# A change to a kernel

A Trainium2 kernel in Tile. Each change is traced through the code before it is run; then its result is given, and at the end why.

## The reference

~~~python
import jax, jax.numpy as jnp
from jax import lax
import numpy as np
D_MODEL = 2048
BATCH = 1
SEQ = 256
DEPTH = 2
CTX_LEN = 256
GRID_W = 64
D_MIX = D_MODEL
HEAD_DIM = 128
ATTN_W = D_MIX // 2
N_HEADS = ATTN_W // HEAD_DIM
N_KV_HEADS = 2
GQA_GROUP = N_HEADS // N_KV_HEADS
KV_W = N_KV_HEADS * HEAD_DIM
POOL_W = D_MIX // 4
POOL_WINDOWS = (2, 4, 8, 16)
POOL_GROUPS = len(POOL_WINDOWS)
POOL_GC = POOL_W // POOL_GROUPS
FOURIER_W = D_MIX - ATTN_W - POOL_W
FOURIER_GROUPS = 4
FOURIER_GC = FOURIER_W // FOURIER_GROUPS
OFF_Q = 0
OFF_K = OFF_Q + ATTN_W
OFF_V = OFF_K + KV_W
OFF_POOL = OFF_V + KV_W
OFF_FOURIER = OFF_POOL + POOL_W
OFF_GATE = OFF_FOURIER + FOURIER_W
IN_W = OFF_GATE + D_MIX
Q_BLOCK = 128
ROPE_THETA = 10000.0
AXIS_ROT = HEAD_DIM // 2
EPS = 1e-6
kernel_name = "hybrid_gqa_pool_fourier_prefix_dit"
def rmsnorm(x, g):
    xf = x.astype(jnp.float32)
    y = xf * lax.rsqrt(jnp.mean(xf * xf, axis=-1, keepdims=True) + EPS)
    return (y * g.astype(jnp.float32)).astype(x.dtype)
def axial_rope_tables(n):
    rows_count = n // GRID_W
    row = jnp.broadcast_to(jnp.arange(rows_count, dtype=jnp.float32)[:, None], (rows_count, GRID_W)).reshape(-1)
    col = jnp.broadcast_to(jnp.arange(GRID_W, dtype=jnp.float32)[None, :], (rows_count, GRID_W)).reshape(-1)
    inv = ROPE_THETA ** (-jnp.arange(0, AXIS_ROT, 2, dtype=jnp.float32) / AXIS_ROT)
    ang = jnp.stack([row[:, None] * inv, col[:, None] * inv], axis=1)
    return jnp.cos(ang), jnp.sin(ang)
def apply_axial_rope(x, cos, sin):
    B, N, H, _ = x.shape
    xr = x.astype(jnp.float32).reshape(B, N, H, 2, 2, AXIS_ROT // 2)
    x1, x2 = xr[..., 0, :], xr[..., 1, :]
    c = cos[None, :, None]
    s = sin[None, :, None]
    out = jnp.stack([x1 * c - x2 * s, x2 * c + x1 * s], axis=-2)
    return out.reshape(B, N, H, HEAD_DIM).astype(x.dtype)
def attend(qg, keys, vals):
    s = jnp.einsum('bqkgd,bskd->bkgqs', qg, keys, preferred_element_type=jnp.float32) * (HEAD_DIM ** -0.5)
    p = jax.nn.softmax(s, axis=-1).astype(vals.dtype)
    return jnp.einsum('bkgqs,bskd->bqkgd', p, vals)
def latent_attention(q, k, v, kc, vc):
    B, N = q.shape[:2]
    keys = jnp.concatenate([kc, k], axis=1)
    vals = jnp.concatenate([vc, v], axis=1)
    nb = N // Q_BLOCK
    qb = q.reshape(B, nb, Q_BLOCK, N_KV_HEADS, GQA_GROUP, HEAD_DIM).transpose(1, 0, 2, 3, 4, 5)
    o = lax.map(lambda qi: attend(qi, keys, vals), qb)
    return o.transpose(1, 0, 2, 3, 4, 5).reshape(B, N, ATTN_W)
def context_attention(qc, kc, vc):
    B, C = qc.shape[:2]
    qg = qc.reshape(B, C, N_KV_HEADS, GQA_GROUP, HEAD_DIM)
    return attend(qg, kc, vc).reshape(B, C, ATTN_W)
def multiscale_pool(u, pool_w, pool_scale):
    B, N, _ = u.shape
    uf = u.astype(jnp.float32).reshape(B, N, POOL_GROUPS, POOL_GC)
    cs = jnp.concatenate([jnp.zeros((B, 1, POOL_GROUPS, POOL_GC), jnp.float32), jnp.cumsum(uf, axis=1)], axis=1)
    t = jnp.arange(N, dtype=jnp.int32)
    outs = []
    for gi, win in enumerate(POOL_WINDOWS):
        lo = jnp.clip(t - win // 2, 0, N - 1)
        hi = jnp.clip(t + (win - win // 2) - 1, 0, N - 1)
        cnt = (hi - lo + 1).astype(jnp.float32)
        csg = cs[:, :, gi]
        win_sum = jnp.take(csg, hi + 1, axis=1) - jnp.take(csg, lo, axis=1)
        outs.append(win_sum / cnt[None, :, None] - uf[:, :, gi])
    pooled = jnp.stack(outs, axis=2).astype(u.dtype)
    y = jnp.einsum('bngc,gcd->bngd', pooled, pool_w).reshape(B, N, POOL_W)
    return y * pool_scale
def fourier_mix(u, fourier_w):
    B, N, _ = u.shape
    uf = u.astype(jnp.float32).reshape(B, N, FOURIER_GROUPS, FOURIER_GC)
    f = jnp.fft.fft2(uf, axes=(1, 3), norm='ortho').real.astype(u.dtype)
    return jnp.einsum('bngc,gcd->bngd', f, fourier_w).reshape(B, N, FOURIER_W)
def split_proj(p):
    return (p[..., OFF_Q:OFF_K], p[..., OFF_K:OFF_V], p[..., OFF_V:OFF_POOL],
            p[..., OFF_POOL:OFF_FOURIER], p[..., OFF_FOURIER:OFF_GATE], p[..., OFF_GATE:])
def merge_branches(att, u_pool, u_four, g, pool_w, pool_scale, fourier_w, w_out):
    mixed = jnp.concatenate([att, multiscale_pool(u_pool, pool_w, pool_scale), fourier_mix(u_four, fourier_w)], axis=-1)
    return (mixed * jax.nn.silu(g)) @ w_out
def setup_inputs(seed: int = 0) -> dict:
    key = jax.random.key(seed)
    ks = jax.random.split(key, 20)
    f32 = jnp.float32
    nrm = lambda k, shape: jax.random.normal(k, shape, f32)
    return {
        "x": nrm(ks[0], (BATCH, SEQ, D_MODEL)),
        "c": nrm(ks[1], (BATCH, D_MODEL)),
        "ctx": nrm(ks[2], (BATCH, CTX_LEN, D_MODEL)),
        "c_ctx": nrm(ks[3], (D_MODEL,)),
        "ada_w": nrm(ks[4], (DEPTH, D_MODEL, 3 * D_MODEL)) * (0.5 * D_MODEL ** -0.5),
        "ada_b": nrm(ks[5], (DEPTH, 3 * D_MODEL)) * 0.01,
        "norm_g": 1.0 + 0.02 * nrm(ks[6], (DEPTH, D_MODEL)),
        "w_in": nrm(ks[7], (DEPTH, D_MODEL, IN_W)) * (D_MODEL ** -0.5),
        "q_norm_g": 1.0 + 0.02 * nrm(ks[8], (DEPTH, HEAD_DIM)),
        "k_norm_g": 1.0 + 0.02 * nrm(ks[9], (DEPTH, HEAD_DIM)),
        "pool_w": nrm(ks[10], (DEPTH, POOL_GROUPS, POOL_GC, POOL_GC)) * (POOL_GC ** -0.5),
        "pool_scale": 1.0 + 0.02 * nrm(ks[11], (DEPTH, POOL_W)),
        "fourier_w": nrm(ks[12], (DEPTH, FOURIER_GROUPS, FOURIER_GC, FOURIER_GC)) * (FOURIER_GC ** -0.5),
        "w_out": nrm(ks[13], (DEPTH, D_MIX, D_MODEL)) * (D_MIX ** -0.5),
        "final_norm_g": 1.0 + 0.02 * nrm(ks[14], (D_MODEL,)),
    }
def reference(x, c, ctx, c_ctx, ada_w, ada_b, norm_g, w_in, q_norm_g, k_norm_g,
              pool_w, pool_scale, fourier_w, w_out, final_norm_g):
    B, N, _ = x.shape
    C = ctx.shape[1]
    cos, sin = axial_rope_tables(N)
    xc = ctx
    for l in range(DEPTH):
        last = l == DEPTH - 1
        shift, scale, gate = jnp.split(jax.nn.silu(c) @ ada_w[l] + ada_b[l], 3, axis=-1)
        shift_c, scale_c, gate_c = jnp.split(jax.nn.silu(c_ctx) @ ada_w[l] + ada_b[l], 3, axis=-1)
        h = rmsnorm(x, norm_g[l]) * (1.0 + scale[:, None]) + shift[:, None]
        hc = rmsnorm(xc, norm_g[l]) * (1.0 + scale_c) + shift_c
        if last:
            pkv = hc @ w_in[l][:, OFF_K:OFF_POOL]
            kc, vc = pkv[..., :KV_W], pkv[..., KV_W:]
        else:
            qc, kc, vc, upc, ufc, gc = split_proj(hc @ w_in[l])
        kc = rmsnorm(kc.reshape(B, C, N_KV_HEADS, HEAD_DIM), k_norm_g[l])
        vc = vc.reshape(B, C, N_KV_HEADS, HEAD_DIM)
        q, k, v, up, uf, g = split_proj(h @ w_in[l])
        q = apply_axial_rope(rmsnorm(q.reshape(B, N, N_HEADS, HEAD_DIM), q_norm_g[l]), cos, sin)
        k = apply_axial_rope(rmsnorm(k.reshape(B, N, N_KV_HEADS, HEAD_DIM), k_norm_g[l]), cos, sin)
        v = v.reshape(B, N, N_KV_HEADS, HEAD_DIM)
        att = latent_attention(q, k, v, kc, vc)
        out = merge_branches(att, up, uf, g, pool_w[l], pool_scale[l], fourier_w[l], w_out[l])
        x_new = x + gate[:, None] * out
        if not last:
            qc = rmsnorm(qc.reshape(B, C, N_HEADS, HEAD_DIM), q_norm_g[l])
            attc = context_attention(qc, kc, vc)
            outc = merge_branches(attc, upc, ufc, gc, pool_w[l], pool_scale[l], fourier_w[l], w_out[l])
            xc = xc + gate_c * outc
        x = x_new
    return rmsnorm(x, final_norm_g)
_drawn_inputs = setup_inputs
def setup_inputs(seed=0):
    import zlib
    import numpy as np
    out = dict(_drawn_inputs(seed))
    spreads = {}
    factors = {'ctx': 5.366,
     'ada_b': 8.0,
     'norm_g': 8.0,
     'q_norm_g': 8.0,
     'k_norm_g': 8.0,
     'pool_scale': 8.0,
     'final_norm_g': 2.787}
    for name, (base, spread) in spreads.items():
        noise = np.random.default_rng([zlib.crc32(name.encode()), seed]).standard_normal(out[name].shape)
        drawn = base * np.exp(spread * noise) if base else spread * noise
        out[name] = __import__('jax').numpy.asarray(drawn.astype(out[name].dtype))
    for name, factor in factors.items():
        out[name] = (out[name] * factor).astype(out[name].dtype)
    return out
~~~

## The kernel

This version passes the check below. Parts that the changes do not touch are left out, as marked.

~~~python
import math
from contextlib import ExitStack
import numpy as np
import concourse.bacc as bacc
import concourse.bass as bass
import concourse.tile as tile
from concourse import mybir
from concourse._compat import with_exitstack
from concourse.bass_utils import run_bass_kernel_spmd
F32 = mybir.dt.float32
F32R = mybir.dt.float32r
I32 = mybir.dt.int32
BF16 = mybir.dt.bfloat16
AF = mybir.ActivationFunctionType
ALU = mybir.AluOpType
AX = mybir.AxisListType
P = 128
D = 2048
KT = D // P
N = 256
C = 256
T = N + C
# ... lines 23 to 29 stand in the diff
    ctx: ExitStack,
    tc: tile.TileContext,
    xT: bass.AP,
    vec: bass.AP,
    cb: bass.AP,
    ada0: bass.AP,
    adar: bass.AP,
    wb: bass.AP,
    wg: bass.AP,
    wo: bass.AP,
    wgs: bass.AP,
    gqk: bass.AP,
    pw: bass.AP,
    fw: bass.AP,
    rope: bass.AP,
    band: bass.AP,
    icnt: bass.AP,
    dft: bass.AP,
    cc: bass.AP,
    sel: bass.AP,
    ident: bass.AP,
    out: bass.AP,
):
    nc = tc.nc
    V, S, G, PE = nc.vector, nc.scalar, nc.gpsimd, nc.tensor
    const = ctx.enter_context(tc.tile_pool(name="const", bufs=1))
    hp = ctx.enter_context(tc.tile_pool(name="hp", bufs=1))
    ap_ = ctx.enter_context(tc.tile_pool(name="ap", bufs=1))
    wp = ctx.enter_context(tc.tile_pool(name="wp", bufs=3))
    t2p = ctx.enter_context(tc.tile_pool(name="t2p", bufs=9))
    sp = ctx.enter_context(tc.tile_pool(name="sp", bufs=4))
    mm = ctx.enter_context(tc.tile_pool(name="mm", bufs=4, space=bass.MemoryType.PSUM))
    sm = ctx.enter_context(tc.tile_pool(name="sm", bufs=4, space=bass.MemoryType.PSUM))
    late = {}
    count = [0]
    def name(s):
        count[0] += 1
        return f"{s}_{count[0]}"
    def t2(s, shape=(P, 512), dt=F32):
        return t2p.tile(list(shape), dt, tag="t2", name=name(s))
    def mmt():
        return mm.tile([P, 512], F32, tag="mm", name=name("mm"))
    def smt():
        return sm.tile([P, 512], F32, tag="sm", name=name("sm"))
    vt = const.tile([P, VW], F32, name="vt")
    nc.sync.dma_start(vt, vec)
    xk = []
    for g in range(4):
        a = ap_.tile([P, 4, T], F32, tag=f"A{g}", name=f"x0_{g}")
        nc.sync.dma_start(a, xT[:, 4 * g : 4 * g + 4])
        xk.append(a)
    idt = const.tile([P, P], F32, name="idt")
    nc.sync.dma_start(idt, ident)
    selt = const.tile([P, 2], F32, name="selt")
    nc.sync.dma_start(selt, sel)
    ones = const.tile([P, P], F32, name="ones")
    V.memset(ones, 1.0)
    epst = const.tile([P, 1], F32, name="epst")
    V.memset(epst, EPS)
    acc = const.tile([P, 64, 2, 2], F32, name="acc")
    V.memset(acc, 0.0)
    ab = [const.tile([P, 2, KT, 2], F32, name=f"ab{l}") for l in range(2)]
    gate = [const.tile([P, KT, 2], F32, name=f"gate{l}") for l in range(2)]
    adab = vt[:, VB : VB + 96]
    ng = vt[:, VG : VG + 32]
    fg = vt[:, VF : VF + 16]
    psc = vt[:, VS : VS + 8]
    def silu(dst, src, tmp):
        S.activation(tmp, src, AF.Tanh, scale=0.5)
# ... lines 99 to 113 stand in the diff
        for v in range(2):
            for j in range(4):
                t = t2("cbtmp")
                silu(cbt[:, v, 512 * j : 512 * j + 512], cbt[:, v, 512 * j : 512 * j + 512], t)
    def ada_units():
# ... lines 119 to 127 stand in the diff
                            junk, raw, 1.0, cbt[:, v, 1024 * h : 1024 * h + 1024],
                            op0=ALU.mult, op1=ALU.mult, accum_out=acc[:, u, h, v : v + 1],
                        )
# ... lines 131 to 143 stand in the diff
        V.tensor_add(dst, dst, adab[:, b0 : b0 + n].unsqueeze(2).to_broadcast([P, n, 2]))
    def scale_cols(dst, l):
        V.tensor_scalar(dst, dst, 1.0, None, op0=ALU.add)
        V.tensor_mul(dst, dst, ng[:, l * KT : (l + 1) * KT].unsqueeze(2).to_broadcast([P, KT, 2]))
    def rstd_row(ss, r):
        S.activation(r, ss, AF.Sqrt, bias=epst, scale=1.0 / D)
        V.reciprocal(r, r)
        return r
    def rsqrt_small(ss, n, final):
        v = sp.tile([P, n], F32, tag="nv", name=name("nv"))
        V.tensor_scalar(v, ss, 1.0 / P, EPS, op0=ALU.mult, op1=ALU.add)
        y = sp.tile([P, n], F32, tag="ny", name=name("ny"))
        t = sp.tile([P, n], F32, tag="nt", name=name("nt"))
        yi, vi = y.bitcast(I32), v.bitcast(I32)
        V.tensor_scalar(yi, vi, 1, None, op0=ALU.logical_shift_right)
        V.tensor_scalar(yi, yi, -1, 0x5F3759DF, op0=ALU.mult, op1=ALU.add)
        for i in range(3):
            f = final if i == 2 else 1.0
            V.scalar_tensor_tensor(t, v, -0.5 * f, y, op0=ALU.mult, op1=ALU.mult)
            V.tensor_mul(t, t, y)
            V.scalar_tensor_tensor(y, t, 1.5 * f, y, op0=ALU.add, op1=ALU.mult)
        return y
    class H:
        def __init__(self, nt, tag):
            self.hi = [hp.tile([P, nt], F32R, tag=f"hh{k}", name=name(tag + "h")) for k in range(KT)]
            self.lo = [hp.tile([P, nt], F32R, tag=f"hl{k}", name=name(tag + "l")) for k in range(KT)]
    def make_h(h, k, x, rstd, l, vs=(0, 1)):
        xn = t2("xn", (P, T))
        al = slice(vs[0] * N, vs[-1] * N + N)
        V.tensor_mul(xn[:, al], x[:, al], rstd[:, al])
        for v in vs:
            c = slice(v * N, v * N + N)
            V.tensor_scalar(xn[:, c], xn[:, c], ab[l][:, 1, k, v : v + 1], ab[l][:, 0, k, v : v + 1], op0=ALU.mult, op1=ALU.add)
        split(xn[:, al], h.hi[k][:, al], h.lo[k][:, al])
    def b_piece(h, accs, kk, hi, lo):
        for tt, a in enumerate(accs):
            c = slice(tt * P, tt * P + P)
            for j in range(2):
                k = 2 * kk + j
                PE.matmul(a, h.hi[k][:, c], hi[:, j], start=(k == 0), stop=False)
                PE.matmul(a, h.hi[k][:, c], lo[:, j], start=False, stop=False)
                PE.matmul(a, h.lo[k][:, c], hi[:, j], start=False, stop=(k == KT - 1))
    def b_chunk(l, ch, h, ntt, nfill):
        accs = [mmt() for _ in range(ntt)]
        for kk in range(8):
            hi, lo = wpiece(wb[l, ch, kk], (P, 2, 512))
            b_piece(h, accs, kk, hi, lo)
            fill(nfill)
        return accs
    def a_tile(w, h, order, nt, nfill):
        a = mmt()
        for half in range(2):
            hi, lo = wpiece(w[half], (P, 8, P))
            for j in range(8):
                k = order[half * 8 + j]
                st, en = half == 0 and j == 0, half == 1 and j == 7
                PE.matmul(a[:, :nt], hi[:, j], h.hi[k][:, :nt], start=st, stop=False)
                PE.matmul(a[:, :nt], hi[:, j], h.lo[k][:, :nt], start=False, stop=False)
                PE.matmul(a[:, :nt], lo[:, j], h.hi[k][:, :nt], start=False, stop=en)
            fill(nfill)
        return a
    def evac_tok(accs, ntt, ncol=512):
        hi = late["q8"].tile([P, 4, 512], F32R, tag="q8", name=name("uh"))
        lo = late["q8"].tile([P, 4, 512], F32R, tag="q8", name=name("ul"))
        for tt in range(ntt):
            split(accs[tt], hi[:, tt], lo[:, tt])
        return hi, lo
    def mm3(o, ah, al, bh, bl, start=True, stop=True):
        PE.matmul(o, ah, bh, start=start, stop=False)
        PE.matmul(o, ah, bl, start=False, stop=False)
        PE.matmul(o, al, bh, start=False, stop=stop)
    def pool_branch(l, u, mixed, off, nst):
        nt = nst * N
        pwt = t2("pw", (P, 4, P))
        nc.sync.dma_start(pwt, pw[l])
        for g in range(4):
# ... lines 220 to 237 left out
            for s in range(nst):
                V.scalar_tensor_tensor(
                    mixed[2][:, g, off + s * N : off + s * N + N], y[:, s * N : s * N + N], psc[:, l * 4 + g : l * 4 + g + 1], it,
                    op0=ALU.mult, op1=ALU.mult,
                )
    def f4(s, shape):
        return late["f4"].tile(list(shape), F32R, tag="f4", name=name(s))
    def fourier_branch(l, u, mixed, off, nst):
        nt = nst * N
        fwt = t2("fw", (P, 512))
        nc.sync.dma_start(fwt, fw[l])
        cct = t2("cct", (P, 2, P))
        nc.sync.dma_start(cct, cc)
        dr = wp.tile([P, 2, 512], F32, tag="raw", name=name("dft"))
        nc.sync.dma_start(dr, dft)
        dh, dl = f4("dh", (P, 2, 512)), f4("dl", (P, 2, 512))
        split(dr, dh, dl)
        fh, fl = f4("fh", (P, 2, 512)), f4("fl", (P, 2, 512))
        for i in range(2):
            f = smt()
            PE.matmul(f, cct[:, i], fwt, start=True, stop=True)
            fs = 1.0 / math.sqrt(N * P)
            S.activation(fh[:, i], f, AF.Copy, scale=fs)
            V.scalar_tensor_tensor(fl[:, i], f, fs, fh[:, i].bitcast(F32), op0=ALU.mult, op1=ALU.subtract)
        for g in range(4):
            c = slice(g * P, g * P + P)
            y = smt()
            for s in range(nst):
                z = smt()
                for mt in range(2):
                    mm3(z, u[0][:, 2 * s + mt, c], u[1][:, 2 * s + mt, c], dh[:, mt], dl[:, mt], mt == 0, mt == 1)
                zh, zl = t2("zh", (P, 512), F32R), t2("zl", (P, 512), F32R)
                split(z, zh, zl)
                for i in range(2):
                    ci = slice(i * N, i * N + N)
                    mm3(y[:, s * N : s * N + N], fh[:, i, c], fl[:, i, c], zh[:, ci], zl[:, ci], i == 0, i == 1)
            S.copy(mixed[3][:, g, off : off + nt], y[:, :nt])
    def rope_tables(l):
        gt = t2("gqk", (P, 4, P))
        nc.sync.dma_start(gt, gqk[l])
        rt = t2("rope", (P, 2, 2, P))
        nc.sync.dma_start(rt, rope)
        gc = const.tile([P, 2, P], F32, tag="gc", name=name("gc"))
        V.tensor_copy(gc, gt[:, 0:4:2])
        tabs = []
        for w in range(2):
            tb = const.tile([P, 2, 2, P], F32, tag=f"tab{w}", name=name("tab"))
            for i in range(2):
# ... lines 286 to 320 stand in the diff
            r = t2("raw")
# ... lines 322 to 344 stand in the diff
                tp = smt()
                for h in range(4):
                    PE.transpose(tp[:, h * P : h * P + P], ps[h][:, i * P : i * P + P], idt)
                ph, pl = t2("pth", (P, 512), F32R), t2("ptl", (P, 512), F32R)
                split(tp, ph, pl)
# ... lines 350 to 355 stand in the diff
        if l == 0:
            mixed = [None] * 4
            for g in range(4):
                mixed[g] = ap_.tile([P, 4, T], F32, tag=f"A{g}", name=name("mix"))
        else:
            mixed = xs
        accs, early = chunk0()
        tabs = rope_tables(l)
        u = evac_tok(accs, ntt)
        eg = {m: gate_evac(a, nt) for m, a in early.items()}
        pool_branch(l, u, mixed, off, nst)
        def gated(m, th):
            mx = mixed[m // 4][:, m % 4, off : off + nt]
# ... lines 369 to 377 stand in the diff
        for tt, a in enumerate(accs):
            r = t2("kraw", (P, 256))
# ... lines 380 to 406 stand in the diff
        if l == 0:
            xs = [None] * 4
            for g in (2, 3, 0, 1):
                xs[g] = ap_.tile([P, 4, T], F32, tag=f"A{g}", name=name("x1"))
                nc.sync.dma_start(xs[g], xT[:, 4 * g : 4 * g + 4])
        fill_to(32 if l == 0 else 128)
# ... lines 413 to 418 stand in the diff
                x = xs[k // 4][:, k % 4, s * N : s * N + N]
                V.scalar_tensor_tensor(x, a[:, s * N - n0 : s * N - n0 + N], gate[l][:, k, s : s + 1], x, op0=ALU.mult, op1=ALU.add)
            x = xs[k // 4][:, k % 4, n0:n1]
            sq = t2("sq", (P, nt))[:, n0:n1]
            S.activation(sq, x, AF.Square)
            if k == 0:
                V.tensor_copy(accv[:, n0:n1], sq)
            elif k < KT - 1:
                V.tensor_add(accv[:, n0:n1], accv[:, n0:n1], sq)
            else:
                ss = smt()[:, : n1 - n0]
                PE.matmul(ss, ones, accv[:, n0:n1], start=True, stop=False)
                PE.matmul(ss, ones, sq, start=False, stop=True)
                rstd_row(ss, rstd[:, n0:n1])
# ... lines 433 to 439 stand in the diff
            for s in range(2):
                a = mmt()
                c = slice(s * N, s * N + N)
                for half, (hi, lo) in enumerate(ws):
                    for j in range(8):
                        kk = korder[half * 8 + j]
                        mm3(a[:, :N], hi[:, j], lo[:, j], m.hi[kk][:, c], m.lo[kk][:, c], half + j == 0, half * 8 + j == 15)
                finish(k, a, (s,))
        return xs, rstd
    def gate_evac(a, nt):
        th = t2("th", (P, nt))
        S.activation(th, a[:, :nt], AF.Tanh, scale=0.5)
        V.scalar_tensor_tensor(th, th, 1.0, a[:, :nt], op0=ALU.add, op1=ALU.mult)
        return th
    h0 = H(T, "h")
    NE = 3
    def startup():
        st = tc.tile_pool(name="st", bufs=8)
        with st as st:
            cs = st.tile([P, KT, 32], F32, tag="cs", bufs=1, name="cs")
            V.memset(cs, 0.0)
            ctmp = st.tile([P, 2 * KT], F32, tag="ctmp", bufs=1, name="ctmp")
            cv = vt[:, VC : VC + 2 * KT]
            S.activation(ctmp, cv, AF.Tanh, scale=0.5)
            V.tensor_scalar(ctmp, ctmp, 1.0, 0.5, op0=ALU.add, op1=ALU.mult)
            V.tensor_mul(cs[:, :, 0:2], ctmp.rearrange("p (k v) -> p k v", v=2), cv.rearrange("p (k v) -> p k v", v=2))
            rstd = st.tile([P, T], F32, tag="rstd", bufs=1, name="rstd0")
            ss = smt()
            for k in range(KT):
                sq = t2("sq")
                S.activation(sq, xk[k // 4][:, k % 4], AF.Square)
                PE.matmul(ss, ones, sq, start=k == 0, stop=k == KT - 1)
# ... lines 472 to 511 stand in the diff
        cbp = ctx.enter_context(tc.tile_pool(name="cbp", bufs=1))
        late["cbt"] = cbp.tile([P, 2, D], F32, name="cbt")
        load_cb()
        return accs, early
    xs, rstd = layer(0, h0, None, startup)
    fill_to(96)
    ada_cols(ab[1][:, 0], 16, 48)
# ... lines 519 to 532 stand in the diff
    band = np.zeros((4, P, 2, N), np.float32)
    icnt = np.zeros((4, P, N), np.float32)
    for gi, win in enumerate(WINDOWS):
        lo = np.clip(t - win // 2, 0, N - 1)
        hi = np.clip(t + (win - win // 2) - 1, 0, N - 1)
        cnt = hi - lo + 1
        m = ((t[:, None] >= lo[None]) & (t[:, None] <= hi[None])).astype(np.float32)
        m[t, t] -= cnt
        band[gi] = m.reshape(2, P, N).transpose(1, 0, 2)
        icnt[gi] = (1.0 / cnt)[None]
    ang = 2 * np.pi * (np.outer(t, t) % N) / N
    d = np.concatenate([np.cos(ang), np.sin(ang)], 1).astype(np.float32)
    dft = d.reshape(2, P, 512).transpose(1, 0, 2)
    e = np.arange(P)
    an = 2 * np.pi * (np.outer(e, e) % P) / P
    cc = np.stack([np.cos(an), -np.sin(an)], 1).astype(np.float32)
    f4 = np.float32
    inv = (f4(10000.0) ** (-np.arange(0, 64, 2, dtype=f4) / f4(64))).astype(f4)
    row = (t // 64).astype(f4)
    col = (t % 64).astype(f4)
    ag = np.stack([row[:, None] * inv, col[:, None] * inv], 1).astype(f8)
    c4 = np.stack([np.cos(ag), np.cos(ag)], 2).reshape(N, P)
    s4 = np.stack([-np.sin(ag), np.sin(ag)], 2).reshape(N, P)
    rope = np.stack([c4, s4]).astype(f4).reshape(2, 2, P, P).transpose(2, 0, 1, 3)
    sel = np.zeros((P, 2), f4)
    sel[0::32, 0] = 1
    sel[1::32, 1] = 1
    return dict(rope=rope, band=band, icnt=icnt, dft=dft, cc=cc, sel=sel, ident=np.eye(P, dtype=f4))
def _layout(x, c, ctx, c_ctx, ada_w, ada_b, norm_g, w_in, q_norm_g, k_norm_g, pool_w, pool_scale, fourier_w, w_out, final_norm_g):
    x, c, ctx, c_ctx, ada_w, ada_b, norm_g, w_in, q_norm_g, k_norm_g, pool_w, pool_scale, fourier_w, w_out, final_norm_g = (
        np.asarray(a) for a in (x, c, ctx, c_ctx, ada_w, ada_b, norm_g, w_in, q_norm_g, k_norm_g, pool_w, pool_scale, fourier_w, w_out, final_norm_g)
    )
    def cols(a):
        return a.reshape(-1, P).T
    t = {}
    t["xT"] = np.concatenate([x[0], ctx[0]], 0).T.reshape(KT, P, T).transpose(1, 0, 2)
    cv = np.stack([c[0], c_ctx], 0)
    t["vec"] = np.concatenate(
# ... lines 571 to 578 stand in the diff
    t["wb"] = wb.reshape(2, 8, 2, P, 5, 512).transpose(0, 4, 1, 3, 2, 5)
    t["wg"] = w_in[:, :, 2560:].reshape(2, 2, 8, P, KT, P).transpose(0, 4, 1, 3, 2, 5)
    t["wgs"] = w_in[0, :, 2560 + 1024 : 2560 + 1024 + 384].reshape(8, 2, P, 384).transpose(0, 2, 1, 3)
    wo = np.concatenate([w_out[:, 1024:], w_out[:, :1024]], 1)
    t["wo"] = wo.reshape(2, 2, 8, P, KT, P).transpose(0, 4, 1, 3, 2, 5)
    def sw(g):
        return g.reshape(2, 2, 2, 32)[:, :, ::-1].reshape(2, P)
    gq = np.stack([q_norm_g, sw(q_norm_g), k_norm_g, sw(k_norm_g)], 1)
    t["gqk"] = np.broadcast_to(gq[:, None], (2, P, 4, P))
    t["pw"] = pool_w.transpose(0, 2, 1, 3)
    t["fw"] = fourier_w.transpose(0, 2, 1, 3).reshape(2, P, 512)
    t.update(_tables())
    return {n: np.ascontiguousarray(a) for n, a in t.items()}
_NAMES = ["xT", "vec", "cb", "ada0", "adar", "wb", "wg", "wo", "wgs", "gqk", "pw", "fw", "rope", "band", "icnt", "dft", "cc", "sel", "ident"]
def kernel(**inputs):
    arrays = _layout(**inputs)
    nc = bacc.Bacc("TRN2", target_bir_lowering=False, num_devices=1, dynamic_dma_scratch_size=1024)
    feeds, args = {}, {}
    for n in _NAMES:
        a = arrays[n]
        feeds[f"in_{n}"] = a
        args[n] = nc.dram_tensor(f"in_{n}", a.shape, mybir.dt.from_np(a.dtype), kind="ExternalInput").ap()
    args["out"] = nc.dram_tensor("out_0", (P, KT, N), F32, kind="ExternalOutput").ap()
# ... lines 602 to 605 left out
    return np.ascontiguousarray(y.transpose(2, 1, 0)).reshape(1, N, D)
~~~

## The check

Each version is built for the chip and then run in the instruction-level simulator with its race detector on. The run must end, and the outputs must be finite and agree with the reference within bounds. A version can fail by a data race, a semaphore race, a deadlock, NaN or inf, wrong values, a read of memory that it has not written, or a refusal by the build. The simulator fills memory that was never written with NaN and refuses most reads of bytes that still belong to an earlier tile. Tile gives a tile its slot at its first write; tiles of one tag take their slots in the order in which the code first writes them, while other ready work may be reordered; a deadlock over slots is found when the kernel is built.

## Change 1, to the kernel above

~~~diff
--- before.py
+++ after.py
@@ -23,7 +23,9 @@
 NH = 8
 EPS = 1e-6
 WINDOWS = (2, 4, 8, 16)
-LOW = -400
+AHEAD = 300
+GROUPS = (1, 1, 2, 2, 2, 2, 2, 2, 1, 1)
+FILL = ((1, 1, 0, 2, 1), (0, 0, 0, 1, 0))
 VB, VG, VF, VS, VC, VW = 0, 96, 128, 144, 152, 184
 @with_exitstack
 def backbone(
@@ -99,15 +101,18 @@
         V.tensor_scalar(tmp, tmp, 1.0, 0.5, op0=ALU.add, op1=ALU.mult)
         V.tensor_mul(dst, tmp, src)
     def split(src, hi, lo):
-        S.copy(hi, src)
+        i = S.copy(hi, src)
         V.tensor_sub(lo, src, hi.bitcast(F32))
+        return i
     def wpiece(ap, shape):
-        raw = wp.tile(list(shape), F32, tag="raw", name=name("raw"))
-        nc.sync.dma_start(raw, ap)
-        hi = wp.tile(list(shape), F32R, tag="whi", name=name("whi"))
-        lo = wp.tile(list(shape), F32R, tag="wlo", name=name("wlo"))
-        split(raw, hi, lo)
+        with tc.high_priority(offset=AHEAD):
+            raw = wp.tile(list(shape), F32, tag="raw", name=name("raw"))
+            nc.sync.dma_start(raw, ap)
+            hi = wp.tile(list(shape), F32R, tag="whi", name=name("whi"))
+            lo = wp.tile(list(shape), F32R, tag="wlo", name=name("wlo"))
+            pace[0] = split(raw, hi, lo)
         return hi, lo
+    pace = [None]
     def load_cb():
         cbt = late["cbt"]
         nc.sync.dma_start(cbt, cb)
@@ -119,9 +124,12 @@
         for u in range(64):
             for h in range(2):
                 rp, cbt = late["rp"], late["cbt"]
-                with tc.high_priority(offset=LOW):
+                if True:
                     raw = rp.tile([P, 1024], F32, tag="araw", name=name("araw"))
-                    nc.sync.dma_start(raw, adar[u, h])
+                    d = nc.sync.dma_start(raw, adar[u, h])
+                    tc.add_manual_dep(
+                        d.ins, pace[0].ins.name, mybir.DependencyInfo(mybir.DependencyClass.Sync, mybir.DependencyReason.DATA)
+                    )
                     for v in range(2 if u < 48 else 1):
                         junk = rp.tile([P, 1024], BF16, tag="ajunk", bufs=1, name=name("ajunk"))
                         V.scalar_tensor_tensor(
@@ -131,13 +139,17 @@
                 yield u
     ada = ada_units()
     done = [0]
+    owed = [0.0]
     def fill(n=1):
-        for _ in range(n):
+        owed[0] += n
+        while owed[0] >= 1 and done[0] < 128:
+            owed[0] -= 1
             if next(ada, None) is not None:
                 done[0] += 1
     def fill_to(n):
         while done[0] < n:
             fill()
+        owed[0] = 0.0
     def ada_cols(dst, u0, b0):
         n = KT
         V.tensor_add(dst, acc[:, u0 : u0 + n, 0, :], acc[:, u0 : u0 + n, 1, :])
@@ -286,35 +298,30 @@
                 V.tensor_mul(tb[:, i], rt[:, i], gt[:, 2 * w + i].unsqueeze(1).to_broadcast([P, 2, P]))
             tabs.append(tb)
         return gc, tabs
-    def norm_rope(raws, nh, col, tabs, w, final):
-        ntt = len(raws)
-        ss = sp.tile([P, ntt, nh], F32, tag="ss", name=name("ss"))
+    def head_rstd(raws, nh, final):
+        ss = sp.tile([P, len(raws), nh], F32, tag="ss", name=name("ss"))
         for i, (tt, r) in enumerate(raws):
             sq = t2("sq", (P, nh, P))
-            S.activation(sq, r[:, col : col + nh * P].rearrange("p (h d) -> p h d", d=P), AF.Square)
+            S.activation(sq, r.rearrange("p (h d) -> p h d", d=P), AF.Square)
             V.tensor_reduce(ss[:, i], sq, axis=AX.X, op=ALU.add)
-        y = rsqrt_small(ss.rearrange("p a b -> p (a b)"), ntt * nh, final)
+        return rsqrt_small(ss.rearrange("p a b -> p (a b)"), len(raws) * nh, final)
+    def rope_one(tt, r, nh, tabs, w):
         gc, tb = tabs[0], tabs[1][w]
-        for i, (tt, r) in enumerate(raws):
-            qn = t2("qn", (P, nh, P))
-            V.tensor_mul(
-                qn, r[:, col : col + nh * P].rearrange("p (h d) -> p h d", d=P),
-                y[:, i * nh : i * nh + nh].unsqueeze(2).to_broadcast([P, nh, P]),
-            )
-            qo = t2("qo", (P, nh, P))
-            if tt >= 2:
-                V.tensor_mul(qo, qn, gc[:, w].unsqueeze(1).to_broadcast([P, nh, P]))
-            else:
-                tm = t2("tm", (P, nh, P))
-                V.tensor_mul(qo, qn, tb[:, 0, tt].unsqueeze(1).to_broadcast([P, nh, P]))
-                for hf in range(2):
-                    shp = dict(a=2, b=2)
-                    src = qn.rearrange("p h (a b c) -> p h a b c", **shp)[:, :, :, 1 - hf]
-                    dst = tm.rearrange("p h (a b c) -> p h a b c", **shp)[:, :, :, hf]
-                    tab = tb[:, 1, tt].rearrange("p (a b c) -> p a b c", **shp)[:, :, hf].unsqueeze(1).to_broadcast([P, nh, 2, 32])
-                    V.tensor_mul(dst, src, tab)
-                V.tensor_add(qo, qo, tm)
-            yield tt, qo
+        qn = r.rearrange("p (h d) -> p h d", d=P)
+        qo = t2("qo", (P, nh, P))
+        if tt >= 2:
+            V.tensor_mul(qo, qn, gc[:, w].unsqueeze(1).to_broadcast([P, nh, P]))
+            return qo
+        tm = t2("tm", (P, nh, P))
+        V.tensor_mul(qo, qn, tb[:, 0, tt].unsqueeze(1).to_broadcast([P, nh, P]))
+        shp = dict(a=2, b=2)
+        for hf in range(2):
+            src = qn.rearrange("p h (a b c) -> p h a b c", **shp)[:, :, :, 1 - hf]
+            dst = tm.rearrange("p h (a b c) -> p h a b c", **shp)[:, :, :, hf]
+            tab = tb[:, 1, tt].rearrange("p (a b c) -> p a b c", **shp)[:, :, hf].unsqueeze(1).to_broadcast([P, nh, 2, 32])
+            V.tensor_mul(dst, src, tab)
+        V.tensor_add(qo, qo, tm)
+        return qo
     def evac_raw(accs):
         res = []
         for tt, a in enumerate(accs):
@@ -322,23 +329,27 @@
             S.copy(r, a)
             res.append((tt, r))
         return res
-    def attention(g, qT, kT, vv, mixed, off, ntt):
+    def attention(g, qT, rq, kT, vv, mixed, off, ntt):
         for qt in range(ntt):
             kts = range(4) if qt < 2 else range(2, 4)
             k0, nk = kts[0] * P, len(kts) * P
             c = slice(qt * P, qt * P + P)
             ck = slice(k0, k0 + nk)
             cg = slice(g * P, g * P + P)
-            ps = []
+            ps, ss = [], []
+            nm = sp.tile([P, 3, 4], F32, tag="nm", name=name("nm"))
             for h in range(4):
                 s = smt()
                 mm3(s[:, :nk], qT[0][:, h, c], qT[1][:, h, c], kT[0][:, g, ck], kT[1][:, g, ck])
-                nm = sp.tile([P, 2], F32, tag="nm", bufs=8, name=name("nm"))
-                V.tensor_reduce(nm[:, 0:1], s[:, :nk], axis=AX.X, op=ALU.max, negate=True)
+                V.tensor_reduce(nm[:, 0, h : h + 1], s[:, :nk], axis=AX.X, op=ALU.max, negate=True)
+                V.tensor_mul(nm[:, 1, h : h + 1], nm[:, 0, h : h + 1], rq[:, 4 * qt + h : 4 * qt + h + 1])
                 p = t2("p")
-                S.activation(p[:, :nk], s[:, :nk], AF.Exp, bias=nm[:, 0:1], accum_out=nm[:, 1:2])
-                V.reciprocal(nm[:, 1:2], nm[:, 1:2])
-                V.tensor_scalar(p[:, :nk], p[:, :nk], nm[:, 1:2], None, op0=ALU.mult)
+                S.activation(
+                    p[:, :nk], s[:, :nk], AF.Exp, bias=nm[:, 1, h : h + 1], scale=rq[:, 4 * qt + h : 4 * qt + h + 1],
+                    accum_out=nm[:, 2, h : h + 1],
+                )
+                V.reciprocal(nm[:, 2, h : h + 1], nm[:, 2, h : h + 1])
+                V.tensor_scalar(p[:, :nk], p[:, :nk], nm[:, 2, h : h + 1], None, op0=ALU.mult)
                 ps.append(p)
             o = smt()
             for i, kt in enumerate(kts):
@@ -350,6 +361,7 @@
                 mm3(o, vv[0][:, kt, cg], vv[1][:, kt, cg], ph, pl, i == 0, i == len(kts) - 1)
             S.copy(mixed[g][:, :, off + qt * P : off + qt * P + P], o.rearrange("p (h n) -> p h n", h=4))
     def layer(l, h, xs, chunk0):
+        make_ctx = late.get('make_ctx')
         nst = 2 if l == 0 else 1
         nt, ntt = nst * N, 2 * nst
         off = 0 if l == 0 else N
@@ -369,9 +381,11 @@
             V.scalar_tensor_tensor(mx, mx, 0.5, th, op0=ALU.mult, op1=ALU.mult)
         for m, th in eg.items():
             gated(m, th)
-        u = evac_tok(b_chunk(l, 1, h, ntt, 1), ntt)
+        u = evac_tok(b_chunk(l, 1, h, ntt, FILL[l][0]), ntt)
+        if l == 1:
+            make_ctx()
         fourier_branch(l, u, mixed, off, nst)
-        accs = b_chunk(l, 2, h, 4, 1)
+        accs = b_chunk(l, 2, h, 4, FILL[l][1])
         kT = f4("kh", (P, 2, T)), f4("kl", (P, 2, T))
         vv = f4("vh", (P, 4, 2 * P)), f4("vl", (P, 4, 2 * P))
         kraw = []
@@ -380,27 +394,33 @@
             S.copy(r, a[:, 0:256])
             kraw.append((tt, r))
             split(a[:, 256:512], vv[0][:, tt], vv[1][:, tt])
-        for tt, ko in norm_rope(kraw, 2, 0, tabs, 1, 1.0):
+        yk = head_rstd(kraw, 2, 1.0)
+        for tt, r in kraw:
+            rv = r.rearrange("p (h d) -> p h d", d=P)
+            V.tensor_mul(rv, rv, yk[:, 2 * tt : 2 * tt + 2].unsqueeze(2).to_broadcast([P, 2, P]))
+            ko = rope_one(tt, r, 2, tabs, 1)
             tp = smt()
             for hh in range(2):
                 PE.transpose(tp[:, hh * P : hh * P + P], ko[:, hh], idt)
             c = slice(tt * P, tt * P + P)
             split(tp[:, : 2 * P].rearrange("p (h n) -> p h n", h=2), kT[0][:, :, c], kT[1][:, :, c])
         for g in range(2):
-            accs = b_chunk(l, 3 + g, h, ntt, 1)
+            accs = b_chunk(l, 3 + g, h, ntt, FILL[l][2])
             qraw = evac_raw(accs)
             qT = [late["q8"].tile([P, 4, T], F32R, tag="q8", name=name("qT")) for _ in range(2)]
-            for tt, qo in norm_rope(qraw, 4, 0, tabs, 0, P ** -0.5):
+            rq = head_rstd(qraw, 4, P ** -0.5)
+            for tt, r in qraw:
+                qo = rope_one(tt, r, 4, tabs, 0)
                 tp = smt()
                 for hh in range(4):
                     PE.transpose(tp[:, hh * P : hh * P + P], qo[:, hh], idt)
                 c = slice(tt * P, tt * P + P)
                 split(tp.rearrange("p (h n) -> p h n", h=4), qT[0][:, :, c], qT[1][:, :, c])
-            attention(g, qT, kT, vv, mixed, off, ntt)
+            attention(g, qT, rq, kT, vv, mixed, off, ntt)
         korder = list(range(8, 16)) + list(range(8))
         for m in korder:
             if m not in eg:
-                gated(m, gate_evac(a_tile(wg[l, m], h, list(range(KT)), nt, 1), nt))
+                gated(m, gate_evac(a_tile(wg[l, m], h, list(range(KT)), nt, FILL[l][3]), nt))
         m = H(nt, "m")
         for k in korder:
             split(mixed[k // 4][:, k % 4, off : off + nt], m.hi[k], m.lo[k])
@@ -413,6 +433,8 @@
         ada_cols(gate[l], 0 if l == 0 else 48, l * 48 + 32)
         accv = const.tile([P, nt], F32, tag="accv", name=name("accv"))
         rstd = const.tile([P, nt], F32, tag="rstd", name=name("rstd"))
+        dum = sp.tile([P, 1], F32, tag="dum", name=name("dum"))
+        S.activation(dum, epst, AF.Sqrt)
         def finish(k, a, ss_):
             n0, n1 = ss_[0] * N, ss_[-1] * N + N
             for s in ss_:
@@ -433,7 +455,7 @@
             if l == 1:
                 S.activation(x, x, AF.Copy, scale=fg[:, k : k + 1])
         for k in range(KT - nst + 1):
-            finish(k, a_tile(wo[l, k], m, korder, nt, 1), range(nst))
+            finish(k, a_tile(wo[l, k], m, korder, nt, FILL[l][4]), range(nst))
         if l == 0:
             k = KT - 1
             ws = [wpiece(wo[l, k, half], (P, 8, P)) for half in range(2)]
@@ -472,40 +494,72 @@
             rstd_row(ss, rstd)
             accs = [mmt() for _ in range(4)]
             early = {8 + i: smt() for i in range(NE)}
-            for j in range(8):
-                a = smt()
-                for kk in range(8):
-                    raw = st.tile([P, 2, 512], F32, tag="a0", name=name("a0"))
-                    nc.sync.dma_start(raw, ada0[j, kk])
-                    for i in range(2):
-                        k = 2 * kk + i
-                        g = k % 4
-                        PE.matmul(a[32 * g : 32 * g + 32], cs[:, k], raw[:, i], start=k < 4, stop=k >= 12, tile_position=(0, 32 * g))
-                ev = t2("ev")
-                S.copy(ev, a)
-                for q in range(4):
-                    PE.matmul(a[:, 2 * q : 2 * q + 2], ev[:, q * P : q * P + P], selt, start=True, stop=True)
-                for w in range(2):
-                    dst = ab[0][:, w, 2 * j : 2 * j + 2]
-                    b0 = w * KT + 2 * j
-                    V.tensor_add(
-                        dst, a[:, 4 * w : 4 * w + 4].rearrange("p (k v) -> p k v", v=2),
-                        adab[:, b0 : b0 + 2].unsqueeze(2).to_broadcast([P, 2, 2]),
-                    )
-                    if w == 1:
-                        V.tensor_scalar(dst, dst, 1.0, None, op0=ALU.add)
-                        V.tensor_mul(dst, dst, ng[:, 2 * j : 2 * j + 2].unsqueeze(2).to_broadcast([P, 2, 2]))
-                for i in range(2):
-                    k = 2 * j + i
-                    make_h(h0, k, xk[k // 4][:, k % 4], rstd, 0)
-                hi, lo = wpiece(wb[0, 0, j], (P, 2, 512))
-                b_piece(h0, accs, j, hi, lo)
-                hi, lo = wpiece(wgs[j], (P, 2, NE * P))
-                for i in range(2):
-                    k = 2 * j + i
-                    for e in range(NE):
-                        c = slice(e * P, e * P + P)
-                        mm3(early[8 + e], hi[:, i, c], lo[:, i, c], h0.hi[k], h0.lo[k], k == 0, k == KT - 1)
+            backlog = []
+            def work(n):
+                for _ in range(min(n, len(backlog))):
+                    o, lt, r, s0, s1 = backlog.pop(0)
+                    PE.matmul(o, lt, r, start=s0, stop=s1)
+            def queue(k0, gs):
+                wh, wl = [], []
+                for i in range(gs):
+                    k = k0 + i
+                    if i % 2 == 0:
+                        b = wpiece(wb[0, 0, k // 2], (P, 2, 512)) if gs == 2 else wpiece(wb[0, 0, k // 2, :, k % 2 : k % 2 + 1], (P, 1, 512))
+                        e = wpiece(wgs[k // 2], (P, 2, NE * P)) if gs == 2 else wpiece(wgs[k // 2, :, k % 2 : k % 2 + 1], (P, 1, NE * P))
+                    hh, hl = h0.hi[k], h0.lo[k]
+                    s0, s1 = k == 0, k == KT - 1
+                    for t, a in enumerate(accs):
+                        c = slice(t * P, t * P + P)
+                        for n_, (x_, w_) in enumerate(((hh, b[0]), (hh, b[1]), (hl, b[0]))):
+                            backlog.append((a, x_[:, c], w_[:, i], s0 and n_ == 0, s1 and n_ == 2))
+                    for t in range(NE):
+                        c = slice(t * P, t * P + P)
+                        for n_, (x_, w_) in enumerate(((hh, e[0]), (hl, e[0]), (hh, e[1]))):
+                            backlog.append((early[8 + t], w_[:, i, c], x_, s0 and n_ == 0, s1 and n_ == 2))
+            pi = 0
+            k0 = 0
+            prev = None
+            with tc.manual_schedule(engines={mybir.EngineType.PE}):
+                for j, gs in enumerate(GROUPS):
+                    a = smt()
+                    w_ = 256 * gs
+                    npc = 4 * gs
+                    kp = KT // npc
+                    for kk in range(npc):
+                        raw = st.tile([P, kp, w_], F32, tag="a0", name=name("a0"))
+                        nc.sync.dma_start(raw, ada0[pi].rearrange("p (k n) -> p k n", k=kp))
+                        pi += 1
+                        if kk == npc // 2 and prev is not None:
+                            queue(*prev)
+                        for i in range(kp):
+                            k = kk * kp + i
+                            g = k % 4
+                            PE.matmul(a[32 * g : 32 * g + 32, :w_], cs[:, k], raw[:, i], start=k < 4, stop=k >= 12, tile_position=(0, 32 * g))
+                        work(-(-len(backlog) // (npc - kk + npc // 2 - 1 if kk >= npc // 2 else npc // 2 - kk)) if backlog else 0)
+                    ev = t2("ev")
+                    S.copy(ev[:, :w_], a[:, :w_])
+                    work(4)
+                    for q in range(2 * gs):
+                        PE.matmul(a[:, 2 * q : 2 * q + 2], ev[:, q * P : q * P + P], selt, start=True, stop=True)
+                    work(4)
+                    for w in range(2):
+                        dst = ab[0][:, w, k0 : k0 + gs]
+                        b0 = w * KT + k0
+                        V.tensor_add(
+                            dst, a[:, 2 * gs * w : 2 * gs * w + 2 * gs].rearrange("p (k v) -> p k v", v=2),
+                            adab[:, b0 : b0 + gs].unsqueeze(2).to_broadcast([P, gs, 2]),
+                        )
+                        if w == 1:
+                            V.tensor_scalar(dst, dst, 1.0, None, op0=ALU.add)
+                            V.tensor_mul(dst, dst, ng[:, k0 : k0 + gs].unsqueeze(2).to_broadcast([P, gs, 2]))
+                    for i in range(gs):
+                        k = k0 + i
+                        make_h(h0, k, xk[k // 4][:, k % 4], rstd, 0)
+                    prev = (k0, gs)
+                    k0 += gs
+                work(len(backlog))
+                queue(*prev)
+                work(len(backlog))
         late["q8"] = ctx.enter_context(tc.tile_pool(name="q8p", bufs=2))
         late["f4"] = ctx.enter_context(tc.tile_pool(name="f4p", bufs=4))
         late["rp"] = ctx.enter_context(tc.tile_pool(name="rp", bufs=2))
@@ -519,14 +573,19 @@
     ada_cols(ab[1][:, 1], 32, 64)
     scale_cols(ab[1][:, 1], 1)
     h1 = H(T, "h")
-    for v in range(2):
+    for k in range(KT):
+        make_h(h1, k, xs[k // 4][:, k % 4], rstd, 1, (0,))
+    x1, rstd1 = xs, rstd
+    def make_ctx():
         for k in range(KT):
-            make_h(h1, k, xs[k // 4][:, k % 4], rstd, 1, (v,))
-    xs, rstd = layer(1, h1, xs, lambda: (b_chunk(1, 0, h1, 2, 1), {}))
+            make_h(h1, k, x1[k // 4][:, k % 4], rstd1, 1, (1,))
+    late["make_ctx"] = make_ctx
+    xs, rstd = layer(1, h1, xs, lambda: (b_chunk(1, 0, h1, 2, 0), {}))
     for g in range(4):
-        o = xs[g][:, :, :N]
-        V.tensor_mul(o, o, rstd.unsqueeze(1).to_broadcast([P, 4, N]))
-        nc.sync.dma_start(out[:, 4 * g : 4 * g + 4], o)
+        for j in range(4):
+            o = xs[g][:, j, :N]
+            (G if j == 3 else V).tensor_mul(o, o, rstd)
+        nc.sync.dma_start(out[:, 4 * g : 4 * g + 4], xs[g][:, :, :N])
 def _tables():
     f8 = np.float64
     t = np.arange(N)
@@ -571,8 +630,13 @@
         [cols(ada_b), cols(norm_g), cols(final_norm_g), cols(pool_scale), cv.reshape(2, KT, P).transpose(2, 1, 0).reshape(P, 2 * KT)], 1
     )
     t["cb"] = np.broadcast_to(cv[None], (P, 2, D))
-    a0 = ada_w[0, :, : 2 * D].reshape(8, 2, P, 2, 8, 256)
-    t["ada0"] = a0.transpose(4, 0, 2, 1, 3, 5).reshape(8, 8, P, 2, 512)
+    ps, k0 = [], 0
+    for gs in GROUPS:
+        c = slice(k0 * P, (k0 + gs) * P)
+        a0 = np.concatenate([ada_w[0, :, :D][:, c], ada_w[0, :, D : 2 * D][:, c]], 1)
+        ps.append(a0.reshape(4 * gs, KT // (4 * gs), P, 256 * gs).transpose(0, 2, 1, 3).reshape(4 * gs, P, 1024))
+        k0 += gs
+    t["ada0"] = np.concatenate(ps, 0)
     ar = np.concatenate([ada_w[0, :, 2 * D :], ada_w[1]], 1)
     t["adar"] = ar.reshape(2, 1024, 64, P).transpose(2, 0, 3, 1)
     wb = np.concatenate([w_in[:, :, 1536:2560], w_in[:, :, 1024:1536], w_in[:, :, 0:1024]], 2)
~~~

### Trace

1. Hunks in order.
- Constants: `LOW` goes; `AHEAD`, `GROUPS` and `FILL` come.
- `split` returns its ACT copy. `wpiece` (tags raw, whi, wlo, 3 slots each) runs at high priority and stores that copy in `pace[0]`.
- `ada_units`: the `adar` DMA gets a manual dependency on `pace[0]`. `fill` counts through `owed`.
- `norm_rope` becomes `head_rstd` plus `rope_one`. For q, the rstd moves into the Exp scale as `rq`; `nm` becomes [P,3,4].
- `layer`: `make_ctx` is called after chunk 1 of layer 1, fill counts come from `FILL`, and a dummy Sqrt `dum` is added.
- Startup: `ada0` comes in 64 pieces over ten groups, with a matmul backlog in manual PE order (4 mm banks, 4 sm banks).
- Tail: `h1` is built for the latent half only, `make_ctx` builds the context half, and the final multiply is split over V and G.
- `_layout`: `ada0` is regrouped.

2. Is `pace[0]` None at the first `fill`? The generator reads `late["rp"]`, which is set at the end of startup. Every startup group has been through `wpiece` by then, and each later `fill` in `b_chunk` and `a_tile` follows a `wpiece`. The dependency points to an earlier-traced copy, which does not wait on this DMA through any tile. The definition of `add_manual_dep` is not printed, so its optional arguments cannot be checked.

3. Do the fill counts cover their consumers? In layer 0, chunk 1 gives 8, chunk 2 gives 8, q gives 0, and the 13 late gate tiles give 13·2·2 = 52, so 68 ≥ 32. The 15 `wo` tiles add 30, making 98, past `fill_to(96)`. In layer 1, 16 gate tiles give 32, which is capped at 128 by `done[0] < 128`. Units 16 to 47 are complete at yield 96. Closed.

4. q scaling. `rq` is the flattened [ntt,4] result, and column `4 * qt + h` matches `ss[:, i]` with head h. The value is positive, so `-max·rq` is the correct Exp bias, and the factor P^-0.5 sits in `final`. RoPE and the gains are linear in q, so the row scale commutes with them. Scale and bias are [P,1] SBUF columns, which the Trainium skill's ScalarE page allows as per-partition operands. The `ny` tag has 4 slots and few live tiles. K is normalised in place before `rope_one`, by `yk[:, 2 * tt : 2 * tt + 2]`. Correct.

5. Startup layout. For gs=1, npc=4, kp=4 and w_=256; for gs=2, npc=8, kp=2 and w_=512. Each piece has 1024 columns, and the total is 4·16 = 64 pieces. `ps` holds [npc, P, kp·w], matching `rearrange("p (k n) -> p k n", k=kp)`. Columns are gs shift tiles, then gs scale tiles. The small selt products fill columns 2q, so w=0 takes 0..2gs-1 and w=1 the rest. k0 runs 0, 1, 2, 4, ..., 12, 14, 15, so a pair always starts even and `wb[0, 0, k // 2]` is right.

6. Can the manual PE order deadlock over slots? First trips: `ss` is written first, then a0, then a1. The early banks are first written after `queue` at j=1, kk=2. By then `ss` has been released by `rstd_row`, and a0 by its `tensor_add`s, none of which needs a later PE instruction. Live sm tiles are a1 plus three early, four of four. a2 waits only on DVE reads of a1.
The weights: one `queue` takes two whi/wlo slots of three. Its backlog meets divisor `npc // 2 - kk` = 1 at kk = npc//2−1 of the next group, so it is empty before the next `queue`. In the last group, `work(len(backlog))` comes before `queue(*prev)`. No cycle appears.

7. PSUM bits at startup. Each quadrant of `a` gets `start=k < 4` once, for its own k=g, and accumulates afterwards. `accs` start only at k==0, n_==0, and each tile has its own bank. The three selt products with start=True after the first clear bits only, and none of the earlier columns is accumulated again. This agrees with the zero-region rule.

8. Deferred context half. `make_ctx` reads `x1[k // 4][:, k % 4]`, and inside `make_h`, with `vs=(1,)`, `al` is columns 256..511. Who writes those bytes between the end of layer 0 and this read? The list `x1` is the same list passed as `xs` to layer 1. There, `off = 0 if l == 0 else N` gives off=256, and the else branch says `mixed = xs`. So the mixed activations of layer 1 live in the context half of the same A tiles.

9. Order in layer 1: `accs, early = chunk0()`, `rope_tables`, `evac_tok`, then `pool_branch(l, u, mixed, off, nst)`. With nst=1, s=0 it writes `mixed[2][:, g, off + s * N : off + s * N + N]`, that is `xs[2][:, g, 256:512]` for g=0..3. After that come chunk 1 and only then `make_ctx()`. For k=8, x is `x1[2][:, 0]` with columns 256..511, the pool output of group 0. k=9, 10 and 11 read groups 1 to 3. k=0..7 and 12..15 are still intact, because `fourier_branch` writes `mixed[3]` after `make_ctx` and attention writes `mixed[0]` and `mixed[1]` later still. Early gates do not interfere, since `early` is `{}` in layer 1.

10. Could Tile order the read before the write? The dependency follows program order: `make_h` is traced after the pool write to the same tile, so it becomes read-after-write. It is ordered and race-free, and it returns the pool values. The old code made both halves before `layer(1, ...)`, so the read came first there.

11. Size of the error. 512 of the 2048 channels of the context hidden state in layer 1 come from pool outputs times `rstd1`, instead of x1. `b_chunk(l, 2, h, 4, ...)` computes kc and vc for token tiles 2 and 3 from all of them. With gains of 8 on q and k the softmax is sharp, and half the keys are context, so weights and values move far beyond rounding. The values stay finite: the bytes are written and bounded.

12. Remaining places. `rstd1` is const tag rstd, one slot; layer 1's `rstd` is first written in `finish`, after `make_ctx` has read. The H tiles' latent halves are read before the context halves are written, on disjoint columns. G multiplies SBUF tiles only. `dum` is written and never read. Nothing here stops the run.

13. Weighing: the overwrite of `xs[2]`'s context half by `pool_branch` before `make_ctx` reads it is certain on every schedule. Slots, banks and fills close. The forecast is a run that ends with finite but wrong outputs; the residual doubt is over the builder's handling of the manual dependency.

Verdict before the run: it gives wrong values (chance of passing: 4 in 100).

### Result

The version gave wrong values.

~~~text
output 0 (1, 256, 2048): relative error 1.408e-01 (under 2e-2 is asked for); farthest at (0, 55, 331): -6.7371087074279785 for -0.8967379331588745
~~~

## Trying a fix

Steps 8 to 11 found this: `make_ctx` reads `x1[2]` after `pool_branch` wrote layer 1's pooled values there. The relative error 1.408e-01 is output 0's, at (0, 55, 331) -6.737 for -0.897. The call must precede that write.

~~~diff
--- before.py
+++ after.py
@@ -376,4 +376,6 @@
         u = evac_tok(accs, ntt)
         eg = {m: gate_evac(a, nt) for m, a in early.items()}
+        if l == 1:
+            make_ctx()
         pool_branch(l, u, mixed, off, nst)
         def gated(m, th):
@@ -383,6 +385,4 @@
             gated(m, th)
         u = evac_tok(b_chunk(l, 1, h, ntt, FILL[l][0]), ntt)
-        if l == 1:
-            make_ctx()
         fourier_branch(l, u, mixed, off, nst)
         accs = b_chunk(l, 2, h, 4, FILL[l][1])
~~~

Every read of the context half is now traced before the first write of `mixed`, so the pool writes wait for those reads. Chunk 0 still needs only latent columns, and the context half of `h1` is still deferred past it. `eg` is empty in layer 1, so the short-lived `xn` tiles find t2 slots. The clean earlier run speaks against a deadlock; a second numeric slip hidden by this one is the main doubt. Chance of passing: 93 in 100.

The patched version passed the check.

The pass confirms that the early call restores the context keys and values; the patched version was not run on a chip. The patch cures the fault and gives up only the deferral past `pool_branch` and chunk 1. The forecast's "Every read of the context half" is too wide: `split(mixed[k // 4][:, k % 4, off : off + nt], m.hi[k], m.lo[k])` still reads those bytes later, then rightly as mixed values. The two hunks form one move.

## Why change 1 failed

The rule comes from the code: a buffer reused under another name must have the last read of its old contents traced before the overwrite. Tile keeps the traced order of conflicting accesses to one tile, so no race is reported. Before the change both halves of `h1` were made before `layer(1, ...)`, which protected these lines in spite of the alias.

A chip would be harmed too: the program itself orders the overwrite before the read (not run).

The trace in hindsight. Step 9 decided it, on the alias found in step 8, and the patched version confirms the cause. Two side remarks are false. Step 7: "The three selt products with start=True after the first" holds only for gs=2; `range(2 * gs)` gives two products when gs=1, so one after the first in four of ten groups. Step 12: "latent halves are read before the context halves are written" is not true of all reads: chunk 2, the q chunks and the gate tiles read them after `make_ctx`; the disjoint columns still hold. The result settles step 2's doubt: the manual dependency was accepted by the build, and the run ended. `pool_branch` is partly left out, but its `mixed[2]` write is printed.

To carry over. When a change defers a computation to a later point, list every write to its source buffers between the old and the new position, under every alias such as `mixed = xs`. A dependency tracker orders a late read after the overwrite without reporting anything.
